# A change to a kernel

A Trainium2 kernel in Tile for eight cores. Each change is traced through the code before it is run; then its result is given, and at the end why.

## The inputs

From the reference program:

~~~python
D_MODEL = 2048
BATCH = 1
SEQ = 256
DEPTH = 1
ATTN_HEAD_DIM = 128
ATTN_HEADS = D_MODEL // ATTN_HEAD_DIM
ATTN_WIDTH = ATTN_HEADS * ATTN_HEAD_DIM
MOBA_BLOCK = 256
MOBA_TOPK = 3
QUERY_CHUNK = 32
SSM_EXPAND = 2
SSM_INNER = SSM_EXPAND * D_MODEL
SSM_HEAD_DIM = 64
SSM_HEADS = SSM_INNER // SSM_HEAD_DIM
SSM_GROUPS = 8
SSM_STATE = 128
SSM_CONV = 4
SSM_CHUNK = 128
SSM_CONV_DIM = SSM_INNER + 2 * SSM_GROUPS * SSM_STATE
N_BRANCHES = 2
D_FF = 4 * D_MODEL
IN_SPLITS = (ATTN_WIDTH, ATTN_WIDTH, ATTN_WIDTH, SSM_INNER, SSM_CONV_DIM, SSM_HEADS, N_BRANCHES * D_MODEL)
IN_COLS = 3 * ATTN_WIDTH + SSM_INNER + SSM_CONV_DIM + SSM_HEADS + N_BRANCHES * D_MODEL
EPS = 1e-6
NEG_INF = -1e30
kernel_name = "hybrid_moba_ssd_gated_block"
_drawn_inputs = setup_float32
def setup_float32(seed: int = 0) -> dict:
    key = jax.random.key(0)
    ks = jax.random.split(key, 18)
    f32 = jnp.float32
    def normal(k, shape, scale):
        return jax.random.normal(k, shape, f32) * scale
    x = normal(ks[0], (BATCH, SEQ, D_MODEL), 1.0)
    mix_norm_w = 1.0 + normal(ks[1], (DEPTH, D_MODEL), 0.02)
    w_in = normal(ks[2], (DEPTH, D_MODEL, IN_COLS), D_MODEL ** -0.5)
    q_norm_w = 1.0 + normal(ks[3], (DEPTH, ATTN_HEAD_DIM), 0.02)
    k_norm_w = 1.0 + normal(ks[4], (DEPTH, ATTN_HEAD_DIM), 0.02)
    conv_w = normal(ks[5], (DEPTH, SSM_CONV, SSM_CONV_DIM), SSM_CONV ** -0.5)
    conv_b = normal(ks[6], (DEPTH, SSM_CONV_DIM), 0.01)
    dt0 = jnp.exp(jax.random.uniform(ks[7], (DEPTH, SSM_HEADS), f32, math.log(1e-3), math.log(1e-1)))
    dt_bias = dt0 + jnp.log(-jnp.expm1(-dt0))
    a_log = jnp.log(jax.random.uniform(ks[8], (DEPTH, SSM_HEADS), f32, 1.0, 16.0))
    d_skip = 1.0 + normal(ks[9], (DEPTH, SSM_HEADS), 0.02)
    ssm_norm_w = 1.0 + normal(ks[10], (DEPTH, SSM_INNER), 0.02)
    w_attn_out = normal(ks[11], (DEPTH, ATTN_WIDTH, D_MODEL), ATTN_WIDTH ** -0.5)
    w_ssm_out = normal(ks[12], (DEPTH, SSM_INNER, D_MODEL), SSM_INNER ** -0.5)
    w_out = normal(ks[13], (DEPTH, D_MODEL, D_MODEL), D_MODEL ** -0.5)
    mlp_norm_w = 1.0 + normal(ks[14], (DEPTH, D_MODEL), 0.02)
    w_up = normal(ks[15], (DEPTH, D_MODEL, D_FF), D_MODEL ** -0.5)
    w_down = normal(ks[16], (DEPTH, D_FF, D_MODEL), D_FF ** -0.5)
    return {"x": x, "mix_norm_w": mix_norm_w, "w_in": w_in, "q_norm_w": q_norm_w, "k_norm_w": k_norm_w,
            "conv_w": conv_w, "conv_b": conv_b, "dt_bias": dt_bias, "a_log": a_log, "d_skip": d_skip,
            "ssm_norm_w": ssm_norm_w, "w_attn_out": w_attn_out, "w_ssm_out": w_ssm_out, "w_out": w_out,
            "mlp_norm_w": mlp_norm_w, "w_up": w_up, "w_down": w_down}
def setup_float32(seed=0):
    import zlib
    import numpy as np
    out = dict(_drawn_inputs(seed))
    spreads = {}
    factors = {'mix_norm_w': 3.267,
     'q_norm_w': 8.0,
     'k_norm_w': 8.0,
     'conv_b': 7.886,
     'd_skip': 200.0,
     'ssm_norm_w': 16.128,
     'mlp_norm_w': 10.126}
    for name, (base, spread) in spreads.items():
        noise = np.random.default_rng([zlib.crc32(name.encode()), seed]).standard_normal(out[name].shape)
        drawn = base * np.exp(spread * noise) if base else spread * noise
        out[name] = __import__('jax').numpy.asarray(drawn.astype(out[name].dtype))
    for name, factor in factors.items():
        out[name] = (out[name] * factor).astype(out[name].dtype)
    return out
def setup_inputs():
    return {k: jnp.asarray(v).astype(jnp.bfloat16) for k, v in setup_float32(0).items()}
~~~

## The kernel

This version passes the check below. Lines that stand in the diff are not repeated here, as marked.

~~~python
import numpy as np
import concourse.bass as bass
from concourse import mybir
F32 = mybir.dt.float32
BF = mybir.dt.bfloat16
ALU = mybir.AluOpType
ACTF = mybir.ActivationFunctionType
AX = mybir.AxisListType
ENG = mybir.EngineType
ALL = ("core_a", "core_b", "hbm")
D = 2048
EPS = 1e-6
def input_shard_spec():
    return {
        "dt_bias": (None, ALL),
        "a_log": (None, ALL),
        "d_skip": (None, ALL),
        "ssm_norm_w": (None, ALL),
        "w_attn_out": (None, None, ALL),
        "w_ssm_out": (None, None, ALL),
        "w_out": (None, None, ALL),
        "mlp_norm_w": (None, ALL),
        "w_up": (None, None, ALL),
        "w_down": (None, None, ALL),
    }
def kernel(tc, ins, outs):
    nc = tc.nc
    out = outs[0]
# ... lines 29 to 36 stand in the diff
    tab = np.zeros((128, 512), np.float32)
    tab[:, 0:128] = (p[:, None] <= p[None, :]).astype(np.float32)
    q0 = p[:, None]
    d0 = p[None, :] - q0
    tab[:, 128:256] = np.where(d0 <= 0, d0, -1e30)
    d1 = np.arange(256)[None, :] - (128 + q0)
    tab[:, 256:512] = np.where(d1 <= 0, d1, -1e30)
    tab_d = nc.inline_tensor(tab, name="mask_tab")
# ... lines 45 to 50 stand in the diff
        ps = es.enter_context(tc.psum_pool(name="ps", bufs=1))
        def acc_tile(shape, name, dt=F32):
# ... lines 53 to 70 stand in the diff
            P.dma_start(out=stgB[2 + 4 * t:6 + 4 * t],
                        in_=cw[t, bass.ds(gpid * 512, 512)].rearrange("(j p) -> j p", p=128))
# ... lines 73 to 95 stand in the diff
        attnG = gpool.tile([128, 8, 512], BF, name="attnG")
        ssmG = gpool.tile([128, 2, 8, 512], BF, name="ssmG")
        ssqG = gpool.tile([128, 8, 2], F32, name="ssqG")
        attnL = gpool.tile([128, 512], BF, name="attnL")
        ssmL = gpool.tile([128, 2, 512], BF, name="ssmL")
        mL = gpool.tile([128, 2, 256], BF, name="mL")
        hL = gpool.tile([128, 2, 256], BF, name="hL")
# ... lines 103 to 126 stand in the diff
        w_qk = []
        for c in range(2):
            t = wtile("w_qk%d" % c, 8, 512)
            nc.sync.dma_start(out=t[:, :, 0:256], in_=wcols(pid * 256, 256)[:, 8 * c:8 * c + 8, :])
            nc.sync.dma_start(out=t[:, :, 256:512], in_=wcols(2048 + pid * 256, 256)[:, 8 * c:8 * c + 8, :])
            w_qk.append(t)
        w_z = []
        for c in range(2):
            t = wtile("w_z%d" % c, 8, 512)
            nc.sync.dma_start(out=t, in_=wcols(6144 + pid * 512, 512)[:, 8 * c:8 * c + 8, :])
            w_z.append(t)
        w_g = []
        for c in range(2):
            t = wtile("w_g%d" % c, 16, 256)
            nc.sync.dma_start(out=t, in_=wcols(16448 + 2048 * c + pid * 256, 256))
            w_g.append(t)
        def wload(name, src, n):
            r = []
            v = src.rearrange("(k p) c -> p k c", p=128)
            for c in range(n):
                t = wtile("%s%d" % (name, c), 16, 256)
                nc.sync.dma_start(out=t, in_=v[:, 16 * c:16 * c + 16, :])
                r.append(t)
            return r
        w_ao = wload("w_ao", ins["w_attn_out"][0], 1)
        w_so = wload("w_so", ins["w_ssm_out"][0], 2)
        w_o = wload("w_o", ins["w_out"][0], 1)
        w_u = []
        for c in range(4):
            t = wtile("w_u%d" % c, 16, 256)
# ... lines 157 to 171 stand in the diff
        V.tensor_copy(cst[:], cB_ps[:])
        mlpc = cst[:, 0:2]
        V.tensor_scalar(cst[:, 2:32], cst[:, 2:32], 0.5, None, op0=ALU.mult)
        def ctap(t, j):
            i = 2 + 4 * t + j if j < 4 else (18 + t if j == 4 else 22 + t)
            return cst[:, i:i + 1]
        def cbias(j):
# ... lines 179 to 259 stand in the diff
        V.tensor_tensor(res[:], ac[:], a3[:, 0:16], op=ALU.subtract)
# ... lines 261 to 321 stand in the diff
            rsq(sq8[:, h, :])
# ... lines 323 to 335 stand in the diff
            lg = pa.tile([128, 384], F32, name="lg", bufs=2)
            V.scalar_tensor_tensor(lg[:], mtab[:, 128:512], slp[:, a:a + 1], s_ps[:], op0=ALU.mult, op1=ALU.add)
            mx = pa.tile([128, 2], F32, name="mx", bufs=2)
            V.tensor_reduce(mx[:, 0:1], lg[:, 0:128], axis=AX.X, op=ALU.max, negate=True)
            V.tensor_reduce(mx[:, 1:2], lg[:, 128:384], axis=AX.X, op=ALU.max, negate=True)
            pr = pa.tile([128, 384], BF, name="pr", bufs=2)
# ... lines 342 to 420 stand in the diff
        hG = pb.tile([128, 2, 8, 256], BF, name="hG")
        uG = pb.tile([128, 4, 8, 512], BF, name="uG")
        uL = pb.tile([128, 4, 512], BF, name="uL")
        oG = pb.tile([128, 2, 8, 256], BF, name="oG")
        oL = pb.tile([128, 2, 256], BF, name="oL")
        r2 = pb.tile([128, 2], F32, name="r2")
        hK = pb.tile([128, 2, 256], F32, name="hK")
        with tc.collective(replica_groups=G, shared_outs=[mG[:], hG[:], ssqG[:], uG[:], oG[:]], sems=11) as cc:
            def bcast2(i, dst, src, pat):
                inc = cc.remote_dma_broadcast_einops(dst, src, remote_sem=cc.sems[i], repeat=pat)
                cc.wait_inc(cc.sems[i], inc, acquire=[dst])
            ya_ps = {}
            for h in range(2):
                ya = acc_tile([128, 2, 128], "ya_ps")
                for ct in range(2):
                    for k in range(16):
                        T.matmul(ya[:, ct, :], lhsT=w_ao[0][:, k, ct * 128:(ct + 1) * 128],
                                 rhs=attnG[:, k // 2, (k % 2) * 256 + h * 128:(k % 2) * 256 + h * 128 + 128],
                                 start=(k == 0), stop=(k == 15))
                ya_ps[h] = ya
            for h in range(2):
                ma = gpool.tile([128, 2, 128], F32, name="ma", bufs=2)
                V.scalar_tensor_tensor(ma[:], gates[:, 0, :, h * 128:(h + 1) * 128], 1.0, ya_ps[h][:], op0=ALU.add, op1=ALU.mult)
                ys = acc_tile([128, 2, 128], "ys_ps")
                for ct in range(2):
                    for k in range(32):
                        T.matmul(ys[:, ct, :], lhsT=w_so[k // 16][:, k % 16, ct * 128:(ct + 1) * 128],
                                 rhs=ssmG[:, h, k // 4, (k % 4) * 128:(k % 4 + 1) * 128], start=(k == 0), stop=(k == 31))
                mb = gpool.tile([128, 2, 128], F32, name="mb")
                V.scalar_tensor_tensor(mb[:], gates[:, 1, :, h * 128:(h + 1) * 128], 1.0, ys[:], op0=ALU.add, op1=ALU.mult)
                V.tensor_tensor(mL[:, h, :].rearrange("p (c t) -> p c t", t=128), ma[:], mb[:], op=ALU.add)
                bcast2(0 + h, mG[:, h], mL[:, h], "R p f -> S p R f")
            sq_ps = tp_tile([128, 2], "sq_ps", F32)
            for h in range(2):
                ho = acc_tile([128, 2, 128], "ho_ps")
                for ct in range(2):
                    for k in range(16):
                        T.matmul(ho[:, ct, :], lhsT=w_o[0][:, k, ct * 128:(ct + 1) * 128],
                                 rhs=mG[:, h, k // 2, (k % 2) * 128:(k % 2 + 1) * 128], start=(k == 0), stop=(k == 15))
                hs = slice(h * 128, (h + 1) * 128)
                V.scalar_tensor_tensor(hT[:, :, hs], ho[:], 0.5, xoT[:, :, hs], op0=ALU.mult, op1=ALU.add)
                for ct in range(2):
                    V.tensor_scalar(hL[:, h, ct * 128:(ct + 1) * 128], hT[:, ct, hs], mlpc[:, ct:ct + 1], None, op0=ALU.mult)
                bcast2(2 + h, hG[:, h], hL[:, h], "R p f -> S p R f")
                h2 = gpool.tile([128, 2, 128], F32, name="h2")
                S.activation(h2[:], hT[:, :, hs], ACTF.Square)
                for ct in range(2):
                    T.matmul(sq_ps[:, h:h + 1], lhsT=h2[:, ct, :], rhs=ones[:, 0:1], start=(ct == 0), stop=(ct == 1))
            V.tensor_copy(ssqL[:], sq_ps[:])
            bcast2(4, ssqG[:], ssqL[:], "R p f -> S p R f")
            V.tensor_reduce(r2[:], ssqG[:].rearrange("p r h -> p h r"), axis=AX.X, op=ALU.add)
            V.tensor_scalar(r2[:], r2[:], 1.0 / D, EPS, op0=ALU.mult, op1=ALU.add)
            V.reciprocal(r2[:], r2[:])
            for h in range(2):
                for m4 in range(2):
                    u_ps = acc_tile([128, 4, 128], "u_ps")
                    for i in range(4):
                        m = 4 * m4 + i
                        for k in range(16):
                            T.matmul(u_ps[:, i, :], lhsT=w_u[m // 2][:, k, (m % 2) * 128:(m % 2 + 1) * 128],
                                     rhs=hG[:, h, k // 2, (k % 2) * 128:(k % 2 + 1) * 128], start=(k == 0), stop=(k == 15))
                    piece = 2 * h + m4
                    uv = u_ps[:].rearrange("p a b -> p (a b)")
                    ur = pb.tile([128, 512], F32, name="ur", bufs=2)
                    S.activation(ur[:], uv, ACTF.Relu)
                    V.tensor_tensor(uL[:, piece, :], ur[:], ur[:], op=ALU.mult)
                    bcast2(5 + piece, uG[:, piece], uL[:, piece], "R p f -> S p R f")
            for h in range(2):
                hk_ps = acc_tile([128, 256], "hk_ps")
                for ct in range(2):
                    T.transpose(hk_ps[:, ct * 128:(ct + 1) * 128], hT[:, ct, h * 128:(h + 1) * 128], identf[:])
                S.copy(hK[:, h, :], hk_ps[:])
            ov = out[0].rearrange("(h p) (r c) -> p h r c", p=128, c=256)
            for h in range(2):
                d_ps = acc_tile([128, 256], "d_ps")
                n = 0
                for m4 in range(2):
                    for rk in range(8):
                        for i in range(4):
                            kk = rk * 8 + m4 * 4 + i
                            T.matmul(d_ps[:], lhsT=uG[:, 2 * h + m4, rk, i * 128:(i + 1) * 128], rhs=w_d[kk // 16][:, kk % 16, :],
                                     start=(n == 0), stop=(n == 63))
                            n += 1
                V.scalar_tensor_tensor(oL[:, h, :], d_ps[:], r2[:, h:h + 1], hK[:, h, :], op0=ALU.mult, op1=ALU.add)
                bcast2(9 + h, oG[:, h], oL[:, h], "R p f -> S p R f")
                nc.sync.dma_start(out=ov[:, h], in_=oG[:, h])
~~~

## The check

Each version is built for the chip and then run in the instruction-level simulator with its race detector on. The run must end, and the outputs must be finite and agree with the reference within bounds. A version can fail by a data race, a semaphore race, a deadlock, NaN or inf, wrong values, a read of memory that it has not written, or a refusal by the build. The simulator fills memory that was never written with NaN and refuses most reads of bytes that still belong to an earlier tile. Tile gives a tile its slot at its first write; tiles of one tag take their slots in the order in which the code first writes them, while other ready work may be reordered; a deadlock over slots is found when the kernel is built.

## Change 1, to the kernel above

~~~diff
--- before.py
+++ after.py
@@ -29,8 +29,6 @@
     G = [list(range(8))]
     x = ins["x"][0]
     w_in = ins["w_in"][0]
-    pid = nc.sync.partition_id()
-    gpid = nc.gpsimd.partition_id()
     slopes = np.exp2(-8.0 * np.arange(1, 17, dtype=np.float32) / 16.0).astype(np.float32).reshape(8, 2)
     slope_d = nc.inline_tensor(slopes, name="slope_tab")
     p = np.arange(128)
@@ -45,6 +43,7 @@
     V, S, T, P = nc.vector, nc.scalar, nc.tensor, nc.gpsimd
     from contextlib import ExitStack
     with ExitStack() as es:
+        es.enter_context(tc.manual_schedule(engines={ENG.PE, ENG.Activation, ENG.DVE, ENG.SP}))
         cpool = es.enter_context(tc.sbuf_pool(name="const", bufs=1))
         wpool = es.enter_context(tc.sbuf_pool(name="wts", bufs=11))
         gpool = es.enter_context(tc.sbuf_pool(name="gath", bufs=1))
@@ -53,18 +52,39 @@
             return ps.tile(shape, dt, name=name, tag="acc", bufs=6)
         def tp_tile(shape, name, dt=BF):
             return ps.tile(shape, dt, name=name, tag="tp", bufs=2)
+        WS = 16 * 264
+        def wtile(name, a, b):
+            t = wpool.tile([128, WS], BF, name=name, tag="w")
+            return t[:, 0:a * b].rearrange("p (a b) -> p a b", b=b)
+        apool = es.enter_context(ExitStack())
+        pa = apool.enter_context(tc.sbuf_pool(name="phA", bufs=1))
+        x_sb = wpool.tile([128, WS], BF, name="x_sb", tag="w")[:, 0:2 * D].rearrange("p (h d) -> p h d", h=2)
+        xr = x.rearrange("(h p) d -> p h d", p=128)
+        XCH = [(0, 2), (2, 8), (8, 16)]
+        def xload(i):
+            a, b = XCH[i]
+            nc.sync.dma_start(out=x_sb[:, :, a * 128:b * 128], in_=xr[:, :, a * 128:b * 128])
+        stgA = cpool.tile([16, 128], BF, name="stgA")
+        nc.scalar.dma_start(out=stgA[:], in_=ins["mix_norm_w"][0].rearrange("(k p) -> k p", p=128))
+        xload(0)
+        pid = nc.sync.partition_id()
+        gpid = nc.gpsimd.partition_id()
+        warm = cpool.tile([128, 256], BF, name="warm")
+        V.memset(warm[:], 0.0)
         ident = cpool.tile([128, 128], BF, name="ident")
         P.memset(ident[:], 1.0)
         P.affine_select(ident[:], ident[:], pattern=[[1, 128]], compare_op=ALU.is_equal, fill=0.0, base=0,
                         channel_multiplier=-1)
+        E_ = cpool.tile([48, 16], BF, name="E_")
+        P.memset(E_[:], 0.0)
+        for j in range(3):
+            P.affine_select(E_[:], E_[:], pattern=[[1, 16]], compare_op=ALU.not_equal, fill=1.0,
+                            base=16 * j, channel_multiplier=-1)
         ones = cpool.tile([128, 128], F32, name="ones")
         V.memset(ones[:], 1.0)
-        identf = cpool.tile([128, 128], F32, name="identf")
-        P.tensor_copy(identf[:], ident[:])
-        stgA = cpool.tile([16, 128], BF, name="stgA")
-        P.dma_start(out=stgA[:], in_=ins["mix_norm_w"][0].rearrange("(k p) -> k p", p=128))
+        mhalf = cpool.tile([128, 4], F32, name="mhalf")
+        V.memset(mhalf[:], -0.5)
         stgB = cpool.tile([38, 128], BF, name="stgB")
-        P.dma_start(out=stgB[0:2], in_=ins["mlp_norm_w"][0].rearrange("(k p) -> k p", p=128))
         cw = ins["conv_w"][0]
         cb_ = ins["conv_b"][0]
         for t in range(4):
@@ -73,23 +93,18 @@
         P.dma_start(out=stgB[18:22], in_=cw[:, bass.ds(4096 + gpid * 128, 128)])
         P.dma_start(out=stgB[22:26], in_=cw[:, bass.ds(5120 + gpid * 128, 128)])
         P.dma_start(out=stgB[26:30], in_=cb_[bass.ds(gpid * 512, 512)].rearrange("(j p) -> j p", p=128))
-        P.dma_start(out=stgB[30:31], in_=cb_[bass.ds(4096 + gpid * 128, 128)].unsqueeze(0))
-        P.dma_start(out=stgB[31:32], in_=cb_[bass.ds(5120 + gpid * 128, 128)].unsqueeze(0))
-        P.dma_start(out=stgB[32:33], in_=ins["q_norm_w"][:, :])
-        P.dma_start(out=stgB[33:34], in_=ins["k_norm_w"][:, :])
-        P.dma_start(out=stgB[34:38], in_=ins["ssm_norm_w"][0].rearrange("(k p) -> k p", p=128))
+        P.dma_start(out=stgB[30:32], in_=cb_[4096:6144].rearrange("(b n) -> b n", b=2)[:, bass.ds(gpid * 128, 128)])
         hv = cpool.tile([128, 24], BF, name="hv")
         for i, n in enumerate(["dt_bias", "a_log", "d_skip"]):
-            P.dma_start(out=hv[:, 8 * i:8 * i + 8], in_=ins[n][0].partition_broadcast(128))
+            nc.scalar.dma_start(out=hv[:, 8 * i:8 * i + 8], in_=ins[n][0].partition_broadcast(128))
+        nc.scalar.dma_start(out=stgB[0:2], in_=ins["mlp_norm_w"][0].rearrange("(k p) -> k p", p=128))
+        nc.scalar.dma_start(out=stgB[32:33], in_=ins["q_norm_w"][:, :])
+        nc.scalar.dma_start(out=stgB[33:34], in_=ins["k_norm_w"][:, :])
+        nc.scalar.dma_start(out=stgB[34:38], in_=ins["ssm_norm_w"][0].rearrange("(k p) -> k p", p=128))
+        mtab = cpool.tile([128, 512], F32, name="mtab")
+        P.dma_start(out=mtab[:], in_=tab_d[:, :])
         slp = cpool.tile([128, 2], F32, name="slp")
         P.dma_start(out=slp[:], in_=slope_d[bass.ds(gpid, 1), :].squeeze(0).partition_broadcast(128))
-        mtab = cpool.tile([128, 512], F32, name="mtab")
-        P.dma_start(out=mtab[:], in_=tab_d[:, :])
-        selb = cpool.tile([48, 16, 128], BF, name="selb")
-        P.memset(selb[:], 0.0)
-        for j in range(3):
-            P.affine_select(selb[:], selb[:], pattern=[[1, 16], [0, 128]], compare_op=ALU.not_equal, fill=1.0,
-                            base=16 * j, channel_multiplier=-1)
         tri = mtab[:, 0:128]
         x_own = cpool.tile([128, 2, 256], BF, name="x_own")
         P.dma_start(out=x_own[:], in_=x.rearrange("(h p) d -> p h d", p=128)[:, :, bass.ds(gpid * 256, 256)])
@@ -103,24 +118,28 @@
         ssqL = gpool.tile([128, 2], F32, name="ssqL")
         hT = gpool.tile([128, 2, 256], F32, name="hT")
         gates = gpool.tile([128, 2, 2, 256], BF, name="gates")
-        WS = 16 * 264
-        def wtile(name, a, b):
-            t = wpool.tile([128, WS], BF, name=name, tag="w")
-            return t[:, 0:a * b].rearrange("p (a b) -> p a b", b=b)
-        apool = es.enter_context(ExitStack())
-        pa = apool.enter_context(tc.sbuf_pool(name="phA", bufs=1))
-        x_sb = wpool.tile([128, WS], BF, name="x_sb", tag="w")[:, 0:2 * D].rearrange("p (h d) -> p h d", h=2)
+        xoT = gpool.tile([128, 2, 256], BF, name="xoT")
         xT = pa.tile([128, 16, 256], BF, name="xT")
-        xr = x.rearrange("(h p) d -> p h d", p=128)
         def wcols(c0, n):
             return w_in[:, bass.ds(c0, n)].rearrange("(k p) c -> p k c", p=128)
-        w_xbc = []
-        for c in range(4):
-            nc.sync.dma_start(out=x_sb[:, :, c * 512:(c + 1) * 512], in_=xr[:, :, c * 512:(c + 1) * 512])
-            t = wtile("w_xbc%d" % c, 4, 768)
-            for (o, c0, n) in ((0, 10240 + pid * 512, 512), (512, 14336 + pid * 128, 128), (640, 15360 + pid * 128, 128)):
-                nc.sync.dma_start(out=t[:, :, o:o + n], in_=wcols(c0, n)[:, 4 * c:4 * c + 4, :])
-            w_xbc.append(t)
+        w_xbc = [None] * 4
+        bcv = w_in[:, 14336:16384].rearrange("(k p) (b n) -> p k b n", p=128, b=2)
+        def wx(a, b):
+            c = a // 4
+            if w_xbc[c] is None:
+                w_xbc[c] = wtile("w_xbc%d" % c, 4, 768)
+            t = w_xbc[c]
+            nc.sync.dma_start(out=t[:, a - 4 * c:b - 4 * c, 0:512], in_=wcols(10240 + pid * 512, 512)[:, a:b, :])
+            for i, c0 in enumerate((14336, 15360)):
+                nc.sync.dma_start(out=t[:, a - 4 * c:b - 4 * c, 512 + 128 * i:640 + 128 * i],
+                                  in_=wcols(c0 + pid * 128, 128)[:, a:b, :])
+        wx(0, 2)
+        xload(1)
+        wx(2, 4)
+        wx(4, 8)
+        xload(2)
+        wx(8, 12)
+        wx(12, 16)
         w_v = wtile("w_v", 16, 264)
         nc.sync.dma_start(out=w_v[:, :, 0:256], in_=wcols(4096 + pid * 256, 256))
         nc.sync.dma_start(out=w_v[:, :, 256:264], in_=wcols(16384 + pid * 8, 8))
@@ -157,15 +176,63 @@
             nc.sync.dma_start(out=t, in_=ins["w_up"][0].rearrange("(k p) c -> p k c", p=128)[:, :, 256 * c:256 * c + 256])
             w_u.append(t)
         w_d = wload("w_d", ins["w_down"][0], 4)
-        mhalf = cpool.tile([128, 4], F32, name="mhalf")
-        V.memset(mhalf[:], -0.5)
         def rsq(t):
             P.tensor_scalar(t, t, EPS, None, op0=ALU.add)
             P.tensor_tensor(t, t, mhalf[:, 0:t.shape[1]], op=ALU.pow)
+        wu_ps = tp_tile([128, 256], "wu_ps", F32)
+        for i in range(14):
+            T.matmul(wu_ps[:], lhsT=warm[:, 0:128], rhs=warm[:], start=True, stop=True)
         cA_ps = tp_tile([128, 16], "cA_ps")
         T.transpose(cA_ps[:], stgA[:], ident[0:16, 0:16])
         mixc = cpool.tile([128, 16], F32, name="mixc")
         V.tensor_copy(mixc[:], cA_ps[:])
+        ss = pa.tile([128, 2, 3], F32, name="ss")
+        junk = pa.tile([128, 1024], BF, name="junk")
+        def xtrans(a, b):
+            for k0 in range(a, b, 2):
+                tp = tp_tile([128, 2, 256], "xtp")
+                for k in range(2):
+                    for h in range(2):
+                        T.transpose(tp[:, k, h * 128:(h + 1) * 128],
+                                    x_sb[:, h, (k0 + k) * 128:(k0 + k + 1) * 128], ident[:])
+                V.tensor_scalar(xT[:, k0, :], tp[:, 0, :], mixc[:, k0:k0 + 1], None, op0=ALU.mult)
+                S.activation(xT[:, k0 + 1, :], tp[:, 1, :], ACTF.Copy, scale=mixc[:, k0 + 1:k0 + 2])
+        def xstat(i):
+            a, b = XCH[i]
+            for h in range(2):
+                S.activation(junk[:, 0:(b - a) * 128], x_sb[:, h, a * 128:b * 128], ACTF.Square, scale=float(D ** -0.5),
+                             accum_out=ss[:, h, i:i + 1])
+        xbc_ps = [acc_tile([128, 256], "xbc_ps%d" % j) for j in range(6)]
+        def xbc_mm(a, b):
+            for k in range(a, b):
+                for j in range(6):
+                    T.matmul(xbc_ps[j][:], lhsT=w_xbc[k // 4][:, k % 4, j * 128:(j + 1) * 128], rhs=xT[:, k, :],
+                             start=(k == 0), stop=(k == 15))
+        xtrans(0, 2)
+        xbc_mm(0, 2)
+        xtrans(2, 8)
+        xstat(0)
+        xstat(1)
+        selb = cpool.tile([48, 16, 128], BF, name="selb")
+        V.tensor_copy(selb[:], E_[:].unsqueeze(2).to_broadcast([48, 16, 128]))
+        identf = cpool.tile([128, 128], F32, name="identf")
+        V.tensor_copy(identf[:], ident[:])
+        xbc_mm(2, 6)
+        xtrans(8, 12)
+        xbc_mm(6, 8)
+        xtrans(12, 16)
+        xstat(2)
+        xbc_mm(8, 12)
+        r = cpool.tile([128, 2], F32, name="r")
+        V.tensor_reduce(r[:], ss[:], axis=AX.X, op=ALU.add)
+        rsq(r[:])
+        rq = cpool.tile([128, 2], F32, name="rq")
+        V.tensor_scalar(rq[:], r[:], float(128 ** -0.5), None, op0=ALU.mult)
+        rh = cpool.tile([128, 2], F32, name="rh")
+        V.tensor_scalar(rh[:], r[:], 0.5, None, op0=ALU.mult)
+        dg = pa.tile([128, 2, 128], F32, name="dg")
+        for h in range(2):
+            V.tensor_scalar(dg[:, h, :], identf[:], r[:, h:h + 1], None, op0=ALU.mult)
         cB_ps = tp_tile([128, 38], "cB_ps")
         T.transpose(cB_ps[:], stgB[:], ident[0:38, 0:38])
         cst = cpool.tile([128, 38], F32, name="cst")
@@ -179,81 +246,108 @@
             return cst[:, 26 + j:27 + j]
         qkw = cpool.tile([128, 1], F32, name="qkw")
         V.scalar_tensor_tensor(qkw[:], cst[:, 32:33], float(128 ** -0.5), cst[:, 33:34], op0=ALU.mult, op1=ALU.mult)
-        ss = pa.tile([128, 2, 4], F32, name="ss")
-        junk = pa.tile([128, 512], BF, name="junk")
-        for c in range(4):
-            for h in range(2):
-                S.activation(junk[:], x_sb[:, h, c * 512:(c + 1) * 512], ACTF.Square, scale=float(D ** -0.5), accum_out=ss[:, h, c:c + 1])
-            tp = tp_tile([128, 4, 256], "xtp")
-            for k in range(4):
-                for h in range(2):
-                    T.transpose(tp[:, k, h * 128:(h + 1) * 128],
-                                x_sb[:, h, c * 512 + k * 128:c * 512 + (k + 1) * 128], ident[:])
-            for k in range(4):
-                kk = 4 * c + k
-                if k % 2 == 0:
-                    V.tensor_scalar(xT[:, kk, :], tp[:, k, :], mixc[:, kk:kk + 1], None, op0=ALU.mult)
-                else:
-                    S.activation(xT[:, kk, :], tp[:, k, :], ACTF.Copy, scale=mixc[:, kk:kk + 1])
-        r = cpool.tile([128, 2], F32, name="r")
-        V.tensor_reduce(r[:], ss[:], axis=AX.X, op=ALU.add)
-        rsq(r[:])
-        rq = cpool.tile([128, 2], F32, name="rq")
-        V.tensor_scalar(rq[:], r[:], float(128 ** -0.5), None, op0=ALU.mult)
-        rh = cpool.tile([128, 2], F32, name="rh")
-        V.tensor_scalar(rh[:], r[:], 0.5, None, op0=ALU.mult)
-        xbc_ps = [acc_tile([128, 256], "xbc_ps%d" % j) for j in range(6)]
-        for k in range(16):
-            for j in range(6):
-                T.matmul(xbc_ps[j][:], lhsT=w_xbc[k // 4][:, k % 4, j * 128:(j + 1) * 128], rhs=xT[:, k, :],
-                         start=(k == 0), stop=(k == 15))
-        dg = pa.tile([128, 2, 128], F32, name="dg")
+        xbc_mm(12, 16)
         rb_ps = tp_tile([128, 256], "rb_ps", F32)
         for h in range(2):
-            V.tensor_scalar(dg[:, h, :], identf[:], r[:, h:h + 1], None, op0=ALU.mult)
             T.matmul(rb_ps[:, h * 128:(h + 1) * 128], lhsT=ones[:], rhs=dg[:, h, :], start=True, stop=True)
         r_bc = pa.tile([128, 256], F32, name="r_bc")
         S.copy(r_bc[:], rb_ps[:])
-        v_ps = [acc_tile([128, 264], "v_ps%d" % h) for h in range(2)]
-        for h in range(2):
-            for k in range(16):
-                T.matmul(v_ps[h][:], lhsT=xT[:, k, h * 128:(h + 1) * 128], rhs=w_v[:, k, :], start=(k == 0), stop=(k == 15))
+        v_ps, qk_ps, z_ps, g_ps = [], [], [], []
+        def stream():
+            for h in range(2):
+                v_ps.append(tp_tile([128, 264], "v_ps%d" % h, F32))
+                for k in range(16):
+                    T.matmul(v_ps[h][:], lhsT=xT[:, k, h * 128:(h + 1) * 128], rhs=w_v[:, k, :], start=(k == 0), stop=(k == 15))
+                    yield 264, None
+                yield 0, "v%d" % h
+            for h in range(2):
+                qk_ps.append(acc_tile([128, 512], "qk_ps%d" % h))
+                for k in range(16):
+                    T.matmul(qk_ps[h][:], lhsT=xT[:, k, h * 128:(h + 1) * 128], rhs=w_qk[k // 8][:, k % 8, :],
+                             start=(k == 0), stop=(k == 15))
+                    yield 512, None
+                yield 0, "qk%d" % h
+            for h in range(2):
+                z_ps.append(acc_tile([128, 512], "z_ps%d" % h))
+                for k in range(16):
+                    T.matmul(z_ps[h][:], lhsT=xT[:, k, h * 128:(h + 1) * 128], rhs=w_z[k // 8][:, k % 8, :],
+                             start=(k == 0), stop=(k == 15))
+                    yield 512, None
+                yield 0, "z%d" % h
+            for b in range(2):
+                for ct in range(2):
+                    g_ps.append(acc_tile([128, 256], "g_ps"))
+                    for k in range(16):
+                        T.matmul(g_ps[-1][:], lhsT=w_g[b][:, k, ct * 128:(ct + 1) * 128], rhs=xT[:, k, :], start=(k == 0), stop=(k == 15))
+                        yield 256, None
+                    yield 0, "g%d" % (2 * b + ct)
+        gen = stream()
+        seen = set()
+        def adv(us):
+            n = us * 1950
+            while n > 0:
+                c, lab = next(gen)
+                n -= c
+                if lab:
+                    seen.add(lab)
+        def adv_to(label):
+            while label not in seen:
+                c, lab = next(gen)
+                if lab:
+                    seen.add(lab)
+        adv_to("v1")
         u_sb = pa.tile([128, 6, 260], BF, name="u_sb")
         V.memset(u_sb[:, :, 0:3], 0.0)
         xc = pa.tile([128, 6, 256], BF, name="xc")
-        for j in (4, 5, 0, 1, 2, 3):
+        ca = {}
+        JO = (4, 5, 0, 1, 2, 3)
+        for j in JO:
             V.tensor_tensor(u_sb[:, j, 3:259], xbc_ps[j][:], r_bc[:], op=ALU.mult)
-            a_ = pa.tile([128, 256], F32, name="cacc", bufs=2)
-            V.tensor_scalar(a_[:], u_sb[:, j, 3:259], ctap(3, j), cbias(j), op0=ALU.mult, op1=ALU.add)
+            ca[j] = pa.tile([128, 256], F32, name="cacc", bufs=6)
+            S.activation(ca[j][:], u_sb[:, j, 3:259], ACTF.Identity, scale=ctap(3, j), bias=cbias(j))
+        def conv(j):
+            a_ = ca[j]
             for t in (2, 1, 0):
                 V.scalar_tensor_tensor(a_[:], u_sb[:, j, t:t + 256], ctap(t, j), a_[:], op0=ALU.mult, op1=ALU.add)
             th = pa.tile([128, 256], F32, name="cth", bufs=2)
             S.activation(th[:], a_[:], ACTF.Tanh)
-            V.scalar_tensor_tensor(xc[:, j, :], th[:], 1.0, a_[:], op0=ALU.add, op1=ALU.mult)
+            P.scalar_tensor_tensor(xc[:, j, :], th[:], 1.0, a_[:], op0=ALU.add, op1=ALU.mult)
+        conv(4)
+        conv(5)
         v_sb = pa.tile([128, 2, 256], BF, name="v_sb")
         dt_ = pa.tile([128, 2, 8], F32, name="dt_")
         dta = pa.tile([128, 2, 8], F32, name="dta")
         for h in range(2):
-            S.activation(v_sb[:, h, :], v_ps[h][:, 0:256], ACTF.Copy, scale=r[:, h:h + 1])
             V.scalar_tensor_tensor(dt_[:, h, :], v_ps[h][:, 256:264], r[:, h:h + 1], hv[:, 0:8], op0=ALU.mult, op1=ALU.add)
         V.scalar_tensor_tensor(dta[:], dt_[:], -1.0, dt_[:], op0=ALU.mult, op1=ALU.min)
+        ea = pa.tile([128, 8], F32, name="ea")
+        S.activation(ea[:], hv[:, 8:16], ACTF.Exp)
         S.activation(dta[:], dta[:], ACTF.Exp)
         S.activation(dta[:], dta[:], ACTF.Ln, bias=1.0)
+        for h in range(2):
+            S.activation(v_sb[:, h, :], v_ps[h][:, 0:256], ACTF.Copy, scale=r[:, h:h + 1])
+        conv(0)
         V.scalar_tensor_tensor(dt_[:], dt_[:], 0.0, dta[:], op0=ALU.max, op1=ALU.add)
-        ea = pa.tile([128, 8], F32, name="ea")
-        S.activation(ea[:], hv[:, 8:16], ACTF.Exp)
         la = pa.tile([128, 2, 8], F32, name="la")
         for h in range(2):
             V.scalar_tensor_tensor(la[:, h, :], dt_[:, h, :], -1.0, ea[:], op0=ALU.mult, op1=ALU.mult)
+        conv(1)
+        adv(3.5)
+        cb_ps = acc_tile([128, 2, 128], "cb_ps")
+        cbm = pa.tile([128, 2, 128], BF, name="cbm")
+        for c in range(2):
+            T.matmul(cb_ps[:, c, :], lhsT=xc[:, 4, c * 128:(c + 1) * 128], rhs=xc[:, 5, c * 128:(c + 1) * 128],
+                     start=True, stop=True)
+        b_ps = tp_tile([128, 128], "b_ps")
+        T.transpose(b_ps[:], xc[:, 4, 0:128], ident[:])
+        b_sb = pa.tile([128, 128], BF, name="b_sb")
+        S.copy(b_sb[:], b_ps[:])
+        adv(0.5)
         ac_ps = tp_tile([128, 32], "ac_ps", F32)
         T.matmul(ac_ps[:, 0:16], lhsT=tri, rhs=la[:].rearrange("p a b -> p (a b)"), start=True, stop=True)
         T.matmul(ac_ps[:, 16:32], lhsT=ones[:], rhs=la[:].rearrange("p a b -> p (a b)"), start=True, stop=True)
         ac = pa.tile([128, 16], F32, name="ac")
         V.tensor_copy(ac[:], ac_ps[:, 0:16])
-        ex = pa.tile([128, 16], F32, name="ex")
-        V.tensor_tensor(ex[:, 0:8], ac_ps[:, 16:24], ac[:, 0:8], op=ALU.subtract)
-        V.tensor_copy(ex[:, 8:16], ac[:, 8:16])
-        S.activation(ex[:], ex[:], ACTF.Exp)
         a3 = pa.tile([128, 48], BF, name="a3")
         res = pa.tile([128, 16], F32, name="res")
         V.tensor_copy(a3[:, 0:16], ac[:])
@@ -261,61 +355,34 @@
         V.tensor_copy(a3[:, 16:32], res[:])
         V.tensor_tensor(res[:], res[:], a3[:, 16:32], op=ALU.subtract)
         V.tensor_copy(a3[:, 32:48], res[:])
+        ex = pa.tile([128, 16], F32, name="ex")
+        V.tensor_tensor(ex[:, 0:8], ac_ps[:, 16:24], ac[:, 0:8], op=ALU.subtract)
+        V.tensor_copy(ex[:, 8:16], ac[:, 8:16])
+        S.activation(ex[:], ex[:], ACTF.Exp)
+        conv(2)
+        adv(1.0)
         a3_ps = tp_tile([48, 128], "a3_ps")
         T.transpose(a3_ps[:], a3[:], ident[:])
         a3T = pa.tile([48, 128], BF, name="a3T")
         V.tensor_copy(a3T[:], a3_ps[:])
-        qk_ps = [acc_tile([128, 512], "qk_ps%d" % h) for h in range(2)]
-        for h in range(2):
-            for k in range(16):
-                T.matmul(qk_ps[h][:], lhsT=xT[:, k, h * 128:(h + 1) * 128], rhs=w_qk[k // 8][:, k % 8, :],
-                         start=(k == 0), stop=(k == 15))
+        conv(3)
+        for c in range(2):
+            V.tensor_tensor(cbm[:, c, :], cb_ps[:, c, :], tri, op=ALU.mult)
         Lx = pa.tile([128, 16, 128], BF, name="Lx")
-        for g in range(4):
+        def decay(g):
             bp = acc_tile([128, 4, 128], "bp")
             for i in range(4):
-                ch = 4 * g + i
-                T.matmul(bp[:, i, :], lhsT=selb[:, ch, :], rhs=a3T[:], start=True, stop=True)
+                T.matmul(bp[:, i, :], lhsT=selb[:, 4 * g + i, :], rhs=a3T[:], start=True, stop=True)
             sg = pa.tile([128, 4, 128], F32, name="sg", bufs=2)
             for i in range(4):
                 ch = 4 * g + i
-                V.tensor_scalar(sg[:, i, :], bp[:, i, :], ac[:, ch:ch + 1], 0.0, op0=ALU.subtract, op1=ALU.min)
-            S.activation(Lx[:, 4 * g:4 * g + 4, :], sg[:], ACTF.Exp)
-        cb_ps = acc_tile([128, 2, 128], "cb_ps")
-        cbm = pa.tile([128, 2, 128], BF, name="cbm")
-        for c in range(2):
-            T.matmul(cb_ps[:, c, :], lhsT=xc[:, 4, c * 128:(c + 1) * 128], rhs=xc[:, 5, c * 128:(c + 1) * 128],
-                     start=True, stop=True)
-        for c in range(2):
-            V.tensor_tensor(cbm[:, c, :], cb_ps[:, c, :], tri, op=ALU.mult)
-        b_ps = tp_tile([128, 128], "b_ps")
-        T.transpose(b_ps[:], xc[:, 4, 0:128], ident[:])
-        b_sb = pa.tile([128, 128], BF, name="b_sb")
-        S.copy(b_sb[:], b_ps[:])
-        xf = pa.tile([128, 2, 8, 64], BF, name="xf")
-        xD = pa.tile([128, 2, 8, 64], BF, name="xD")
-        for c in range(2):
-            xs_ps = tp_tile([128, 512], "xs_ps")
-            for j in range(4):
-                T.transpose(xs_ps[:, j * 128:(j + 1) * 128], xc[:, j, c * 128:(c + 1) * 128], ident[:])
-            xv = xs_ps[:].rearrange("p (h e) -> p h e", e=64)
-            V.tensor_tensor(xf[:, c], xv, dt_[:, c, :].unsqueeze(2).to_broadcast([128, 8, 64]), op=ALU.mult)
-            V.tensor_tensor(xD[:, c], xv, hv[:, 16:24].unsqueeze(2).to_broadcast([128, 8, 64]), op=ALU.mult)
-        xfd = pa.tile([128, 8, 64], BF, name="xfd")
-        P.tensor_tensor(xfd[:], xf[:, 0], ex[:, 0:8].unsqueeze(2).to_broadcast([128, 8, 64]), op=ALU.mult)
-        Mx = pa.tile([128, 2, 8, 128], BF, name="Mx")
-        for c in range(2):
-            V.tensor_tensor(Mx[:, c], Lx[:, 8 * c:8 * c + 8, :], cbm[:, c, :].unsqueeze(1).to_broadcast([128, 8, 128]),
-                            op=ALU.mult)
-        st_ps = acc_tile([128, 512], "st_ps")
-        T.matmul(st_ps[:], lhsT=b_sb[:], rhs=xfd[:].rearrange("p h e -> p (h e)"), start=True, stop=True)
-        st = pa.tile([128, 512], BF, name="st")
-        S.copy(st[:], st_ps[:])
+                S.activation(sg[:, i, :], bp[:, i, :], ACTF.Relu, scale=-1.0, bias=ac[:, ch:ch + 1])
+            S.activation(Lx[:, 4 * g:4 * g + 4, :], sg[:], ACTF.Exp, scale=-1.0)
         sq8 = pa.tile([128, 2, 4], F32, name="sq8")
         qk = pa.tile([128, 2, 512], BF, name="qk")
         qT = pa.tile([128, 2, 256], BF, name="qT")
         kT = pa.tile([128, 2, 256], BF, name="kT")
-        for h in range(2):
+        def qk_norm(h):
             for i in range(4):
                 S.activation(junk[:, 0:128], qk_ps[h][:, i * 128:(i + 1) * 128], ACTF.Square, scale=rq[:, h:h + 1],
                              accum_out=sq8[:, h, i:i + 1])
@@ -323,13 +390,56 @@
             V.tensor_scalar(sq8[:, h, :], sq8[:, h, :], r[:, h:h + 1], None, op0=ALU.mult)
             V.tensor_tensor(qk[:, h, :].rearrange("p (i d) -> p i d", d=128), qk_ps[h][:].rearrange("p (i d) -> p i d", d=128),
                             sq8[:, h, :].unsqueeze(2).to_broadcast([128, 4, 128]), op=ALU.mult)
+        def qk_trans(h):
             qk_tp = tp_tile([128, 4, 128], "qk_tp")
             for i in range(4):
                 T.transpose(qk_tp[:, i, :], qk[:, h, i * 128:(i + 1) * 128], ident[:])
             S.activation(qT[:, :, h * 128:(h + 1) * 128], qk_tp[:, 0:2, :], ACTF.Copy, scale=qkw[:])
             V.tensor_copy(kT[:, :, h * 128:(h + 1) * 128], qk_tp[:, 2:4, :])
-        at_ps = None
-        for a in range(2):
+        xs = pa.tile([128, 2, 8, 64], BF, name="xs")
+        xf = pa.tile([128, 2, 8, 64], BF, name="xf")
+        xD = pa.tile([128, 2, 8, 64], BF, name="xD")
+        xfd = pa.tile([128, 8, 64], BF, name="xfd")
+        def xs_trans(c):
+            xs_ps = tp_tile([128, 512], "xs_ps")
+            for j in range(4):
+                T.transpose(xs_ps[:, j * 128:(j + 1) * 128], xc[:, j, c * 128:(c + 1) * 128], ident[:])
+            xv = xs_ps[:].rearrange("p (h e) -> p h e", e=64)
+            V.tensor_tensor(xf[:, c], xv, dt_[:, c, :].unsqueeze(2).to_broadcast([128, 8, 64]), op=ALU.mult)
+            S.copy(xs[:, c], xv)
+            if c == 0:
+                P.tensor_tensor(xfd[:], xf[:, 0], ex[:, 0:8].unsqueeze(2).to_broadcast([128, 8, 64]), op=ALU.mult)
+            P.tensor_tensor(xD[:, c], xs[:, c], hv[:, 16:24].unsqueeze(2).to_broadcast([128, 8, 64]), op=ALU.mult)
+        Mx = pa.tile([128, 2, 8, 128], BF, name="Mx")
+        def mx_mul(c):
+            V.tensor_tensor(Mx[:, c], Lx[:, 8 * c:8 * c + 8, :], cbm[:, c, :].unsqueeze(1).to_broadcast([128, 8, 128]),
+                            op=ALU.mult)
+        adv_to("qk0")
+        qk_norm(0)
+        adv(1.0)
+        decay(0)
+        adv(1.0)
+        xs_trans(0)
+        adv(0.5)
+        decay(1)
+        qk_trans(0)
+        adv(0.5)
+        xs_trans(1)
+        adv_to("qk1")
+        qk_norm(1)
+        mx_mul(0)
+        decay(2)
+        st_ps = acc_tile([128, 512], "st_ps")
+        T.matmul(st_ps[:], lhsT=b_sb[:], rhs=xfd[:].rearrange("p h e -> p (h e)"), start=True, stop=True)
+        st = pa.tile([128, 512], BF, name="st")
+        S.copy(st[:], st_ps[:])
+        adv(1.5)
+        decay(3)
+        adv(1.5)
+        qk_trans(1)
+        mx_mul(1)
+        adv(1.0)
+        def scores(a):
             s_ps = acc_tile([128, 384], "s_ps")
             T.matmul(s_ps[:, 0:128], lhsT=qT[:, a, 0:128], rhs=kT[:, a, 0:128], start=True, stop=True)
             T.matmul(s_ps[:, 128:384], lhsT=qT[:, a, 128:256], rhs=kT[:, a, :], start=True, stop=True)
@@ -342,79 +452,106 @@
             sm = pa.tile([128, 2], F32, name="sm", bufs=2)
             S.activation(pr[:, 0:128], lg[:, 0:128], ACTF.Exp, bias=mx[:, 0:1], accum_out=sm[:, 0:1])
             S.activation(pr[:, 128:384], lg[:, 128:384], ACTF.Exp, bias=mx[:, 1:2], accum_out=sm[:, 1:2])
+            return pr, sm
+        def probs(a, pr, sm):
             V.reciprocal(sm[:], sm[:])
             V.tensor_scalar(pr[:, 0:128], pr[:, 0:128], sm[:, 0:1], None, op0=ALU.mult)
             V.tensor_scalar(pr[:, 128:384], pr[:, 128:384], sm[:, 1:2], None, op0=ALU.mult)
+        def p_trans(a, pr):
             p_tp = tp_tile([128, 3, 128], "p_tp")
             for i in range(3):
                 T.transpose(p_tp[:, i, :], pr[:, i * 128:(i + 1) * 128], ident[:])
             pT = pa.tile([128, 3, 128], BF, name="pT", bufs=2)
             S.copy(pT[:], p_tp[:])
+            return pT
+        def attn_out(a, pT):
             at_ps = acc_tile([128, 256], "at_ps")
             T.matmul(at_ps[:, 0:128], lhsT=v_sb[:, 0, a * 128:(a + 1) * 128], rhs=pT[:, 0, :], start=True, stop=True)
             T.matmul(at_ps[:, 128:256], lhsT=v_sb[:, 0, a * 128:(a + 1) * 128], rhs=pT[:, 1, :], start=True, stop=False)
             T.matmul(at_ps[:, 128:256], lhsT=v_sb[:, 1, a * 128:(a + 1) * 128], rhs=pT[:, 2, :], start=False, stop=True)
             S.copy(attnL[:, a * 256:(a + 1) * 256], at_ps[:])
+        zt = pa.tile([128, 2, 512], BF, name="zt")
+        def z_act(c):
+            tz = pa.tile([128, 512], BF, name="tz", bufs=2)
+            S.activation(tz[:], z_ps[c][:], ACTF.Tanh, scale=rh[:, c:c + 1])
+            V.scalar_tensor_tensor(zt[:, c, :], tz[:], 1.0, z_ps[c][:], op0=ALU.add, op1=ALU.mult)
+        def ssd_y(c):
+            y_ps = acc_tile([128, 512], "y_ps")
+            T.matmul(y_ps[:], lhsT=ident[:], rhs=xD[:, c].rearrange("p h e -> p (h e)"), start=True, stop=False)
+            for h in range(8):
+                T.matmul(y_ps[:, h * 64:(h + 1) * 64], lhsT=Mx[:, c, h, :], rhs=xf[:, c, h, :], start=False, stop=(h == 7))
+            yg = pa.tile([128, 512], F32, name="yg", bufs=2)
+            if c == 0:
+                V.scalar_tensor_tensor(yg[:], y_ps[:], rh[:, c:c + 1], zt[:, c, :], op0=ALU.mult, op1=ALU.mult)
+            else:
+                yo_ps = acc_tile([128, 512], "yo_ps")
+                T.matmul(yo_ps[:], lhsT=xc[:, 5, 128:256], rhs=st[:], start=True, stop=True)
+                yo = pa.tile([128, 8, 64], F32, name="yo")
+                V.tensor_tensor(yo[:], yo_ps[:].rearrange("p (h e) -> p h e", e=64),
+                                ex[:, 8:16].unsqueeze(2).to_broadcast([128, 8, 64]), op=ALU.mult)
+                yv = yo[:].rearrange("p h e -> p (h e)")
+                V.tensor_tensor(yv, yv, y_ps[:], op=ALU.add)
+                V.scalar_tensor_tensor(yg[:], yv, rh[:, c:c + 1], zt[:, c, :], op0=ALU.mult, op1=ALU.mult)
+            sy = pa.tile([128, 1], F32, name="sy", bufs=2)
+            S.activation(junk[:, 0:512], yg[:], ACTF.Square, scale=float(512 ** -0.5), accum_out=sy[:])
+            rsq(sy[:])
+            yn = pa.tile([128, 512], BF, name="yn", bufs=2)
+            V.tensor_scalar(yn[:], yg[:], sy[:], None, op0=ALU.mult)
+            return yn
+        def y_trans(c, yn):
+            y_tp = tp_tile([128, 4, 128], "y_tp")
+            for j in range(4):
+                T.transpose(y_tp[:, j, :], yn[:, j * 128:(j + 1) * 128], ident[:])
+            for j in range(4):
+                if j % 2 == 0:
+                    V.tensor_scalar(ssmL[:, c, j * 128:(j + 1) * 128], y_tp[:, j, :], cst[:, 34 + j:35 + j], None, op0=ALU.mult)
+                else:
+                    S.activation(ssmL[:, c, j * 128:(j + 1) * 128], y_tp[:, j, :], ACTF.Copy, scale=cst[:, 34 + j:35 + j])
+        def gate_act(i):
+            b, ct = divmod(i, 2)
+            gv = pa.tile([128, 256], F32, name="gv", bufs=2)
+            V.tensor_tensor(gv[:], g_ps[i][:], r_bc[:], op=ALU.mult)
+            S.activation(gates[:, b, ct, :], gv[:], ACTF.Tanh, scale=0.5)
         with tc.collective(replica_groups=G, shared_outs=[attnG[:], ssmG[:]], sems=3) as cc:
             def bcast(i, dst, src, pat):
                 inc = cc.remote_dma_broadcast_einops(dst, src, remote_sem=cc.sems[i], repeat=pat)
                 cc.wait_inc(cc.sems[i], inc, acquire=[dst])
+            sa = scores(0)
+            adv_to("z0")
+            sb = scores(1)
+            probs(0, *sa)
+            z_act(0)
+            adv(0.8)
+            pT0 = p_trans(0, sa[0])
+            probs(1, *sb)
+            adv(0.8)
+            attn_out(0, pT0)
+            pT1 = p_trans(1, sb[0])
+            adv(0.8)
+            attn_out(1, pT1)
             bcast(0, attnG[:], attnL[:], "R p f -> S p R f")
-            z_ps = [acc_tile([128, 512], "z_ps%d" % h) for h in range(2)]
-            for h in range(2):
-                for k in range(16):
-                    T.matmul(z_ps[h][:], lhsT=xT[:, k, h * 128:(h + 1) * 128], rhs=w_z[k // 8][:, k % 8, :],
-                             start=(k == 0), stop=(k == 15))
-            zt = pa.tile([128, 2, 512], BF, name="zt")
-            for c in range(2):
-                tz = pa.tile([128, 512], BF, name="tz", bufs=2)
-                S.activation(tz[:], z_ps[c][:], ACTF.Tanh, scale=rh[:, c:c + 1])
-                V.scalar_tensor_tensor(zt[:, c, :], tz[:], 1.0, z_ps[c][:], op0=ALU.add, op1=ALU.mult)
-            for c in range(2):
-                y_ps = acc_tile([128, 512], "y_ps")
-                T.matmul(y_ps[:], lhsT=ident[:], rhs=xD[:, c].rearrange("p h e -> p (h e)"), start=True, stop=False)
-                for h in range(8):
-                    T.matmul(y_ps[:, h * 64:(h + 1) * 64], lhsT=Mx[:, c, h, :], rhs=xf[:, c, h, :], start=False, stop=(h == 7))
-                yg = pa.tile([128, 512], F32, name="yg", bufs=2)
-                if c == 0:
-                    V.scalar_tensor_tensor(yg[:], y_ps[:], rh[:, c:c + 1], zt[:, c, :], op0=ALU.mult, op1=ALU.mult)
-                else:
-                    yo_ps = acc_tile([128, 512], "yo_ps")
-                    T.matmul(yo_ps[:], lhsT=xc[:, 5, 128:256], rhs=st[:], start=True, stop=True)
-                    yo = pa.tile([128, 8, 64], F32, name="yo")
-                    V.tensor_tensor(yo[:], yo_ps[:].rearrange("p (h e) -> p h e", e=64),
-                                    ex[:, 8:16].unsqueeze(2).to_broadcast([128, 8, 64]), op=ALU.mult)
-                    yv = yo[:].rearrange("p h e -> p (h e)")
-                    V.tensor_tensor(yv, yv, y_ps[:], op=ALU.add)
-                    V.scalar_tensor_tensor(yg[:], yv, rh[:, c:c + 1], zt[:, c, :], op0=ALU.mult, op1=ALU.mult)
-                sy = pa.tile([128, 1], F32, name="sy", bufs=2)
-                S.activation(junk[:], yg[:], ACTF.Square, scale=float(512 ** -0.5), accum_out=sy[:])
-                rsq(sy[:])
-                yn = pa.tile([128, 512], BF, name="yn", bufs=2)
-                V.tensor_scalar(yn[:], yg[:], sy[:], None, op0=ALU.mult)
-                y_tp = tp_tile([128, 4, 128], "y_tp")
-                for j in range(4):
-                    T.transpose(y_tp[:, j, :], yn[:, j * 128:(j + 1) * 128], ident[:])
-                for j in range(4):
-                    if j % 2 == 0:
-                        V.tensor_scalar(ssmL[:, c, j * 128:(j + 1) * 128], y_tp[:, j, :], cst[:, 34 + j:35 + j], None, op0=ALU.mult)
-                    else:
-                        S.activation(ssmL[:, c, j * 128:(j + 1) * 128], y_tp[:, j, :], ACTF.Copy, scale=cst[:, 34 + j:35 + j])
-                bcast(1 + c, ssmG[:, c], ssmL[:, c], "R p f -> S p R f")
-            for b in range(2):
-                for ct in range(2):
-                    g_ps = acc_tile([128, 256], "g_ps")
-                    for k in range(16):
-                        T.matmul(g_ps[:], lhsT=w_g[b][:, k, ct * 128:(ct + 1) * 128], rhs=xT[:, k, :], start=(k == 0), stop=(k == 15))
-                    gv = pa.tile([128, 256], F32, name="gv", bufs=2)
-                    V.tensor_tensor(gv[:], g_ps[:], r_bc[:], op=ALU.mult)
-                    S.activation(gates[:, b, ct, :], gv[:], ACTF.Tanh, scale=0.5)
+            yn0 = ssd_y(0)
+            adv_to("z1")
+            z_act(1)
+            adv(0.5)
+            y_trans(0, yn0)
+            bcast(1, ssmG[:, 0], ssmL[:, 0], "R p f -> S p R f")
+            yn1 = ssd_y(1)
+            adv_to("g0")
+            gate_act(0)
+            adv_to("g1")
+            y_trans(1, yn1)
+            bcast(2, ssmG[:, 1], ssmL[:, 1], "R p f -> S p R f")
+            gate_act(1)
             xo_ps = tp_tile([128, 2, 256], "xo_ps")
             for ct in range(2):
                 for h in range(2):
                     T.transpose(xo_ps[:, ct, h * 128:(h + 1) * 128], x_own[:, h, ct * 128:(ct + 1) * 128], ident[:])
-            xoT = gpool.tile([128, 2, 256], BF, name="xoT")
             V.tensor_copy(xoT[:], xo_ps[:])
+            adv_to("g2")
+            gate_act(2)
+            adv_to("g3")
+            gate_act(3)
         apool.close()
         pb = es.enter_context(tc.sbuf_pool(name="phB", bufs=1))
         mG = pb.tile([128, 2, 8, 256], BF, name="mG")
~~~

### Trace

1. Hunks in order.
 - `pid`, `gpid` move below the first x load.
 - `manual_schedule` on PE, Activation, DVE, SP: those run in code order; Pool stays free.
 - `wtile`, `x_sb`, `XCH`, `stgA`, `warm`, `E_`, `mhalf` come early; constant DMAs split between Pool and Activation; `stgB[30:32]` becomes one DMA.
 - `wx` fills `w_xbc` in five pieces; `xoT` is declared earlier.
 - `xtrans`, `xstat`, `xbc_mm` interleave; `ss` has 3 columns, `junk` 1024; `selb` is expanded from `E_`.
 - `stream()` interleaves v, qk, z, g matmuls; v moves to tag `tp`; `cacc` gets 6 bufs; Pool computes `xc`.
 - `decay` moves to Activation; new `xs`; `xD` moves to Pool; attention and SSD become functions, reordered.

2. Input pieces. `XCH` gives 0–2, 2–8, 8–16: 256, 768 and 1024 columns, all 2048. `wx(0,2)` writes `t[:, 0:2]`, `wx(2,4)` writes `t[:, 2:4]`; `wx(4,8)`, `(8,12)`, `(12,16)` each fill 0:4 of tiles 1, 2, 3. Columns 0:512, 512:640, 640:768 make the 768. Every byte read at `w_xbc[k // 4][:, k % 4, ...]` is written. `xtrans` trips are k0=0; 2,4,6; 8,10; 12,14, and each `xbc_mm` range follows its transposes.

3. Constants. `cb_[4096:6144]` as (b n) has n=1024, so the rows begin at 4096+128·gpid and 5120+128·gpid, as in the removed pair. `stgB` rows 0:2, 2:18, 18:26, 26:30, 30:32, 32, 33, 34:38 cover all 38. `E_` is filled with 1 where 16j−p+i=0; copying along 128 columns gives the old `selb`. `mixc`, `mhalf`, `identf`, `ones` are written before their readers in code order. `bcv` is unused.

4. Statistics. `ss[:, h, i:i+1]` is written for h=0,1 and i=0,1,2 before the reduce, so no unwritten column is summed. `junk` is 1024 wide, equal to the largest chunk, and only Activation writes it.

5. Can tag `tp` (2 slots) deadlock with PE in order? First writes: wu, cA, eight xtp, cB, rb, v0, v1, b, ac, a3, xs0, qk_tp0, xs1, qk_tp1, p0, p1, y0, y1, xo, then sq.
 - `wu_ps` has no reader, so its release depends on PE alone.
 - v0 needs cB read: `V.tensor_copy(cst[:], cB_ps[:])` is earlier. v1 needs `S.copy(r_bc[:], rb_ps[:])`, earlier.
 - b and ac need v0 and v1 free: the `dt_` and `v_sb` reads precede `b_ps`.
 - a3 needs b free: `S.copy(b_sb...)` is earlier. xs0 needs ac free: its last read, in `ex`, is earlier.
 Later ones are read in the function that writes them. No accessor follows the tile that needs its slot.

6. Tag `acc` (6 slots). After six xbc tiles, `adv(3.5)` is 6825 units: 14 qk0 matmuls. cb follows; `adv(0.5)` is 975: 2 more, 16. `adv(1.0)` is 1950: label qk0, then 4 of qk1. qk1 reaches 8, 12, 14, 16 around decay(0), decay(1). Order: qk0, cb, qk1, bp0, bp1, bp2, st, z0, bp3, s0, s1, z1, at0, at1, y0, g0, y1, yo, g1, g2, g3.
 - The u_sb reads of all six xbc tiles precede qk0.
 - For st, z0 and bp3: `qk_norm(0)` frees qk0's slot, the `cbm` multiply cb's and `qk_norm(1)` qk1's, all earlier.
 - `z_act(0)`, which frees z0's slot, stands before at1; `z_act(1)`, which frees z1's, before yo; `ssd_y(0)`, which frees y0's, before g3.
 z0 takes 6, 6, 4 =16 matmuls; z1 takes 4, 4, 4 and the rest in `adv_to("z1")`. `adv_to` never passes the generator's end. Six plus two tiles are eight banks, and the Trainium skill's PSUM page gives eight, so tiles do not share one.

7. Tag `w` (11 slots). x_sb is tile 1, w_xbc 2–5, w_v 6, w_qk 7–8, w_z 9–10, w_g 11–12. w_g1 waits for w_xbc0's matmuls, the last in `xbc_mm(2, 6)`, which need no later SP load. w_d3, tile 24, waits for w_ao; only the last matmuls use it and the output DMA follows. Which engine carries `cc.wait_inc` is not printed; nothing printed puts it on SP ahead of these loads.

8. Accumulation. xbc groups have a bank each, so interleaving with xtp or v starts cannot clear their bits. `cb_ps` columns hold finished groups; a later start clears bits, not data. In `ssd_y` one start covers all 512 columns before eight adds, with no other start in that bank.

9. Arithmetic. `Identity` with scale and bias equals the removed multiply-add on halved taps. `sg`=relu(ac−bp), then exp(−sg)=exp(min(bp−ac,0)): the old value, bounded by 1. `xs` copies bf16 values, so `xD` is unchanged. `xf` still uses `dt_`.

10. Pool operands. `P.scalar_tensor_tensor(xc...)` reads `th` and `a_`, both SBUF; `xD` reads `xs` and `hv`, both SBUF, while `xs_ps` is read only by V and S. `cth` has 2 bufs: its third tanh waits for Pool, whose multiply needs only earlier work. The Trainium skill does not say that Pool lacks this instruction.

11. Space, bytes per partition. wts 11·8448=92928. gath 38984. const about 9820. phA about 74400: growth is cacc 4096, xs 2048, junk 1024. All tags together: about 216130, against 208 KiB = 212992 in the Trainium skill's SBUF page (approximate there). Is it refused?
 gath's ma, mb, h2 (4096), and mL, hL, hT (4096) are first written after `attn` broadcast work, in phase B after `apool.close()`. Slots come at first write, so phase A holds about 207940, which fits. Phase B: 92928+38984+9820+68640, about 210370, fits. If every tag of a pool were reserved when the pool opens, phase A would be about 3 KiB over; the printed lines do not settle that, and it is the chief risk.

12. Pipelined buffers. `pr`, `sm`, `mx`, `lg` have 2 bufs and two uses each; `probs(0)` after `scores(1)` reads its own tile. `yn`, `yg`, `sy` likewise. `gv` has 2 bufs over four gates, each read by its tanh in the same call. `xoT` is written before phase B reads it.

13. Weighing. No slot cycle, unwritten read or changed value was found. The riskiest new access is v in the two-slot `tp` tag, closed by the `v_sb` activations standing before `b_ps`. The remaining doubt is space in phase A, possible but not shown. The forecast is a pass.

Verdict before the run: it passes the check (chance of passing: 66 in 100).

### Result

The version was refused by the build.

~~~text
ValueError: I-508: Engine Pool is invalid for TensorScalarPtr instruction. Must be DVE. A scalar_tensor_tensor runs only on the Vector engine (DVE), and the compiler refuses the program. Use nc.vector.scalar_tensor_tensor
~~~

## Trying a fix

The build names engine Pool and the instruction TensorScalarPtr, and says that a scalar_tensor_tensor must be on DVE. The one printed call of that kind on Pool is `P.scalar_tensor_tensor(xc[:, j, :], th[:], 1.0, a_[:], ...)` in `conv`, which runs for all six j. The change moved it there from `V`. Step 10 checked only that its operands lie in SBUF, which does not make the form legal on Pool. Every other printed call of this form uses `V`. A repair has to supply (th + 1) * a_ in legal instructions. Moving the line back to `V` would do, but would undo the move to Pool. Two Pool instructions keep it: a `tensor_scalar` add with an immediate, as in `rsq`, then a `tensor_tensor` multiply, as for `xfd`.

~~~diff
--- before.py
+++ after.py
@@ -312,5 +312,6 @@
             th = pa.tile([128, 256], F32, name="cth", bufs=2)
             S.activation(th[:], a_[:], ACTF.Tanh)
-            P.scalar_tensor_tensor(xc[:, j, :], th[:], 1.0, a_[:], op0=ALU.add, op1=ALU.mult)
+            P.tensor_scalar(th[:], th[:], 1.0, None, op0=ALU.add)
+            P.tensor_tensor(xc[:, j, :], th[:], a_[:], op=ALU.mult)
         conv(4)
         conv(5)
~~~

Both replacement forms already run on Pool in the version that passed, and the arithmetic stays in float32 until `xc` is written. `th` gains an in-place write, with no new tile; its slot is freed after the multiply, as before, so no slot cycle appears. The remaining risk is a second fault behind the refusal, chiefly phase A's space: about 216130 bytes if every tag is reserved at once, against about 208 KiB. A pass is still more likely. Chance of passing: 77 in 100.

The patched version was refused by the build.

~~~text
ValueError: Not enough space for pool "phA" with 72.8125 kb per partition, max_allocated=0 in MemoryType.SB. There was 69.25 kb per partition left
Pool allocated at kernel.py:60
~~~

### A second try, on top of the first

The instruction refusal is gone, and a fault that it hid now shows. Pool "phA" needs 72.8125 kb per partition where 69.25 kb is left, so 3.5625 kb, or 3648 bytes, is missing. Space for all its tags is therefore reserved together, the case that step 11 left open. The change added `cacc` slots, 4096 bytes, `xs`, 2048, and 1024 for `junk`. Cutting `cacc` back would block Activation, which writes all six before the convolutions read them. A repair has to free 3648 bytes without that. `sg` and `yg` each reserve two slots of 512 float32 values, 4096 bytes, and their uses do not overlap: all four `decay` calls precede `ssd_y(0)`. One shared tag saves 4096 bytes. Sharing `gv` with `cth` would save only 2048.

~~~diff
--- before.py
+++ after.py
@@ -375,5 +375,5 @@
             for i in range(4):
                 T.matmul(bp[:, i, :], lhsT=selb[:, 4 * g + i, :], rhs=a3T[:], start=True, stop=True)
-            sg = pa.tile([128, 4, 128], F32, name="sg", bufs=2)
+            sg = pa.tile([128, 4, 128], F32, name="sg", tag="sgyg", bufs=2)
             for i in range(4):
                 ch = 4 * g + i
@@ -482,5 +482,5 @@
             for h in range(8):
                 T.matmul(y_ps[:, h * 64:(h + 1) * 64], lhsT=Mx[:, c, h, :], rhs=xf[:, c, h, :], start=False, stop=(h == 7))
-            yg = pa.tile([128, 512], F32, name="yg", bufs=2)
+            yg = pa.tile([128, 512], F32, name="yg", tag="sgyg", bufs=2)
             if c == 0:
                 V.scalar_tensor_tensor(yg[:], y_ps[:], rh[:, c:c + 1], zt[:, c, :], op0=ALU.mult, op1=ALU.mult)
~~~

The pool falls from 72.8125 to 68.8125 kb, below 69.25. Phase B's tiles total about 67 kb and also fit. The two `yg` tiles take the slots of the last two `sg` tiles, whose final readers are the `Exp` activations in `decay(2)` and `decay(3)`, earlier in code order, so no slot cycle arises. What remains is a fault at a later stage, such as a cycle between ordered engines and Pool; none was found. Chance of passing: 80 in 100.

The patched version passed the check.

The run confirms both repairs together; the shared tag was never run alone, and the patched version was not run on a chip. The patch cures the fault for the check. Pool now issues two instructions per convolution instead of one. Sharing the slots gives up no overlap: `mx_mul(1)`, earlier on `V`, already waits for the `Exp` of `decay(2)` and `decay(3)`. No other printed place needs mending.

## Why change 1 failed

Two rules decide the case, and both come from the messages. A `scalar_tensor_tensor` is legal on the Vector engine only, wherever its operands lie; before the change, `V` issued this one. A pool is refused unless the slots of all its tags fit together in the space left when it is allocated, even if some are first written late; before the change, smaller `cacc` and `junk` and no `xs` kept the pool within it.

On a chip. The build refuses this version, so no program exists and nothing reaches a chip.

The trace in hindsight. Step 10 went wrong. It quoted `P.scalar_tensor_tensor(xc...)`, checked only that its operands lie in SBUF, and then took it without support that Pool accepts the instruction. Step 13 carried the gap on: it called v in tag `tp` the riskiest new access and left the Pool call out. The printed code hinted at the answer: in the passing kernel every printed `scalar_tensor_tensor` is on `V`, while Pool's printed compute calls are `tensor_scalar`, `tensor_tensor`, `tensor_copy`, `memset` and `affine_select`. The diff also showed this one line moving from `V` to `P`.

Step 11 had nearly the right total, about 3 KiB over, and named whole reservation as the chief risk. It then took the other reading: that tiles of `gath` first written in phase B leave their bytes to phase A. A slot is given to a tile at its first write, but the pool's room is set aside beforehand. The second run settled this, with a shortfall of 3648 bytes, and the patched version passed once 4096 were saved.

To carry over. When a change moves an instruction from `V` to `P`, check that Pool accepts that instruction, not only that its operands are in SBUF: `scalar_tensor_tensor` runs only on the Vector engine. When a change adds tiles or buffers, add up every tag of every open pool at full size, because late first writes do not shrink a pool's reservation.
